# A change to a kernel

A Trainium2 kernel in raw Bass. Each change is traced through the code before it is run; then its result is given, and at the end why.

## The inputs

From the reference program:

~~~python
D_MODEL = 1024
BATCH = 1
SEQ = 512
DEPTH = 2
CHUNK = 64
N_META = 16
D_FF = 4 * D_MODEL
EPS = 1e-5
CONV_DIM = D_MODEL // 2
CONV_WIDTH = 31
POOL_DIM = D_MODEL // 2
POOL_WINDOWS = (2, 4, 8, 16)
POOL_GROUP = POOL_DIM // len(POOL_WINDOWS)
EVEN_IN = 2 * CONV_DIM + POOL_DIM
EVEN_MIX = CONV_DIM + POOL_DIM
GLA_HEADS = 4
GLA_DK = D_MODEL // 2
GLA_DV = D_MODEL
GLA_HK = GLA_DK // GLA_HEADS
GLA_HV = GLA_DV // GLA_HEADS
GLA_GATE_RANK = 16
GLA_GATE_NORM = 16.0
ODD_IN = 2 * GLA_DK + 2 * GLA_DV + GLA_GATE_RANK
N_EVEN = (DEPTH + 1) // 2
N_ODD = DEPTH // 2
kernel_name = "hybrid_conv_pool_gla_trunk"
_drawn_inputs = setup_inputs
def setup_inputs(seed: int = 0) -> dict:
    key = jax.random.key(seed)
    ks = jax.random.split(key, 21)
    f32 = jnp.float32
    nrm = lambda k, shape, scale: jax.random.normal(k, shape, f32) * scale
    return {
        "x": nrm(ks[0], (BATCH, SEQ, D_MODEL), 1.0),
        "meta_tokens": nrm(ks[1], (N_META, D_MODEL), 1.0),
        "mix_norm_g": 1.0 + nrm(ks[2], (DEPTH, D_MODEL), 0.02),
        "ffn_norm_g": 1.0 + nrm(ks[3], (DEPTH, D_MODEL), 0.02),
        "ffn_w1": nrm(ks[4], (DEPTH, D_MODEL, D_FF), D_MODEL ** -0.5),
        "ffn_w2": nrm(ks[5], (DEPTH, D_FF, D_MODEL), D_FF ** -0.5),
        "cp_w_in": nrm(ks[6], (N_EVEN, D_MODEL, EVEN_IN), D_MODEL ** -0.5),
        "cp_conv_w": nrm(ks[7], (N_EVEN, CONV_WIDTH, CONV_DIM), CONV_WIDTH ** -0.5),
        "cp_conv_b": nrm(ks[8], (N_EVEN, CONV_DIM), 0.02),
        "cp_ln_g": 1.0 + nrm(ks[9], (N_EVEN, CONV_DIM), 0.02),
        "cp_ln_b": nrm(ks[10], (N_EVEN, CONV_DIM), 0.02),
        "cp_pool_w": nrm(ks[11], (N_EVEN, len(POOL_WINDOWS), POOL_GROUP, POOL_GROUP), POOL_GROUP ** -0.5),
        "cp_pool_scale": 1.0 + nrm(ks[12], (N_EVEN, POOL_DIM), 0.02),
        "cp_w_out": nrm(ks[13], (N_EVEN, EVEN_MIX, D_MODEL), EVEN_MIX ** -0.5),
        "gla_w_in": nrm(ks[14], (N_ODD, D_MODEL, ODD_IN), D_MODEL ** -0.5),
        "gla_gate_w2": nrm(ks[15], (N_ODD, GLA_GATE_RANK, GLA_DK), GLA_GATE_RANK ** -0.5),
        "gla_gate_b": nrm(ks[16], (N_ODD, GLA_DK), 0.02),
        "gla_head_g": 1.0 + nrm(ks[17], (N_ODD, GLA_HV), 0.02),
        "gla_w_out": nrm(ks[18], (N_ODD, GLA_DV, D_MODEL), GLA_DV ** -0.5),
        "final_norm_g": 1.0 + nrm(ks[19], (D_MODEL,), 0.02),
    }
def setup_inputs(seed=0):
    import zlib
    import numpy as np
    out = dict(_drawn_inputs(seed))
    spreads = {}
    factors = {'cp_conv_b': 3.287,
     'cp_ln_g': 5.285,
     'cp_ln_b': 5.55,
     'cp_pool_scale': 4.45,
     'gla_gate_b': 8.0,
     'gla_head_g': 31.512,
     'final_norm_g': 8.083,
     'ffn_norm_g': 4.63}
    for name, (base, spread) in spreads.items():
        noise = np.random.default_rng([zlib.crc32(name.encode()), seed]).standard_normal(out[name].shape)
        drawn = base * np.exp(spread * noise) if base else spread * noise
        out[name] = __import__('jax').numpy.asarray(drawn.astype(out[name].dtype))
    for name, factor in factors.items():
        out[name] = (out[name] * factor).astype(out[name].dtype)
    return out
~~~

## The kernel

This version passes the check below. Parts that the changes do not touch are left out, as marked.

~~~python
from contextlib import ExitStack
import concourse.bass as bass
from concourse import mybir
F32 = mybir.dt.float32
F32R = mybir.dt.float32r
ALU = mybir.AluOpType
ACT = mybir.ActivationFunctionType
P = 128
EPS = 1e-5
META = 16
SEQ = 512
TOK = META + SEQ
D = 1024
KD = D // P
FF = 4 * D
FBLK = FF // D
CONV = 512
CT = CONV // P
# ... lines 19 to 21 left out
HEADS = 4
# ... lines 23 to 25 left out
HV = DV // HEADS
RANK = 16
LOW = 2 * META
STACK = 2 * LOW
# ... lines 30 to 32 left out
TT = SEQ // P
NS = 4
BANK = 512
# ... lines 36 to 39 left out
PE_TAPS = [(c, t) for c in SHIFTS for t in range(2 * SHIFTS[c] - 1)]
# ... lines 41 to 45 left out
V_MIX, V_FFN, V_FIN = 0, 2 * KD, 4 * KD
V_CB = V_FIN + KD
V_LG, V_LB, V_PS, V_GB = V_CB + CT, V_CB + 2 * CT, V_CB + 3 * CT, V_CB + 4 * CT
V_HG = V_GB + DK // P
NV = V_HG + HV // P
# ... lines 51 to 54 left out
B_V = B_F0 + 8 * FBLK
B_K, B_Q, B_G = B_V + 4, B_V + 6, B_V + 8
B_OUT1 = B_G + 4
B_F1 = B_OUT1 + 4
NB = B_F1 + 8 * FBLK
PAIRS = [KD // 2] * (2 * FBLK - 1) + [KD // 2 - 1]
PARTS = [4] * (2 * FBLK - 1) + [5]
HALF = TOK // 2
# ... lines 63 to 69 stand in the diff
GROUPS = [0]
for _b in range(NB):
    GROUPS.append(GROUPS[-1] + (4 if pair_block(_b) else 2))
FB_GROUPS = GROUPS[B_F0 + 8] - GROUPS[B_F0]
def group(n):
    return GROUPS[n // 2] + n % 2
def plan_slots():
# ... lines 77 to 86 left out
    def add(names):
        for n in names:
            slot[n] = len(slot)
    def ffn(layer, norm):
        for fb in range(FBLK):
# ... lines 92 to 101 left out
                        ("y", KD - 2, 1), ("tstat", 4, 1), ("y", KD - 1, 1))
    add(order)
    add(ffn(0, 1))
    add([("r",), ("v", 0, 0), ("tstat", 2), ("stat", 2), ("v", 0, 1), ("v", 0, 2), ("v", 0, 3), ("gate", 0),
# ... lines 106 to 114 stand in the diff
    add([("o", NCH - 1), ("g", KD - 2), ("hn", TT - 1), ("hb", TT - 1), ("g", KD - 1)])
    add(("out1", k) for k in range(KD))
    add(ffn(1, 3))
    return slot
SLOT = plan_slots()
# ... lines 120 to 147 left out
def build_trunk(nc, x, meta_tokens, mix_norm_g, ffn_norm_g, ffn_w1, ffn_w2, cp_w_in, cp_conv_w,
                cp_conv_b, cp_ln_g, cp_ln_b, cp_pool_w, cp_pool_scale, cp_w_out, gla_w_in,
                gla_gate_w2, gla_gate_b, gla_head_g, gla_w_out, final_norm_g, out):
    with ExitStack() as ctx:
        def sb(name, shape, dt=F32, stack=ctx):
            return stack.enter_context(nc.sbuf_tensor(name, shape, dt))
        def sem(name):
            return ctx.enter_context(nc.semaphore(name))
        ps = ctx.enter_context(nc.psum_tensor("ps", [P, NS, 2 * BANK], F32))
        h = sb("h", [P, KD, TOK])
        with ExitStack() as last:
# ... lines 159 to 167 stand in the diff
        rstd_tok = sb("rstd_tok", [P, TT + 1])
        std_head = sb("std_head", [P, HEADS])
        rstd_head = sb("rstd_head", [P, HEADS])
        raw = sb("raw", [P, 2, 2 * KD * P])
        w_hi = sb("w_hi", [P, 2, 2 * KD * P], F32R)
        w_lo = sb("w_lo", [P, 2, 2 * KD * P], F32R)
# ... lines 174 to 181 left out
        cw_rows = sb("cw_rows", [TAPS * CT, P])
        vec = sb("vec", [P, NV])
        cw = sb("cw", [P, TAPS * CT])
# ... lines 185 to 192 stand in the diff
                xmeta = sb("xmeta", [META, D], F32, start)
            a_hi = sb("a_hi", [P, KD, TOK], F32R, part)
            with ExitStack() as early:
                sb("below_pin", [P, PG, TOK], F32, early)
                pin = sb("pin", [P, PG, WMAX + TOK], F32, early)
            a_lo = sb("a_lo", [P, KD, TOK], F32R, part)
            sb("pin_end", [P, PG, WMAX], F32, part)
            with ExitStack() as mixer0:
# ... lines 201 to 207 left out
                x_phase = sb("x_phase", [P, 2, 2, (TAPS - 1 + TOK) // 2], F32, mixer0)
                cw_phase = sb("cw_phase", [P, 2, 2, (TAPS + 1) // 2, 2], F32, mixer0)
                cb_phase = sb("cb_phase", [P, 2, 2], F32, mixer0)
                ident_half = sb("ident_half", [P, PHASE], F32, mixer0)
                diag = sb("diag", [P, DIAGS, 2, PHASE], F32, mixer0)
                gw2_raw = sb("gw2_raw", [P, DK], F32, mixer0)
# ... lines 214 to 229 stand in the diff
            km = sb("km", [P, 2, STACK], F32, gla)
            dm = sb("dm", [P, HEADS, META], F32, gla)
        with ExitStack() as paired:
            c_hi = sb("c_hi", [P, 8, KD // 2, HALF], F32R, paired)
            c_lo = sb("c_lo", [P, 8, KD // 2, HALF], F32R, paired)
            s_sum = sb("s_sum", [P, 4, KD // 2, P], F32, paired)
# ... lines 236 to 243 stand in the diff
        work = [relu[:, 0, :], relu[:, 1, :], act2[:, 0, :], act2[:, 1, :]]
        conv_sum, centred_sq_sum = h_sq[:, 0, :], h_sq[:, 1, :]
        x_normed = h[:, :, :].rearrange("p k t -> p (k t)")[:, 0:TT * D].rearrange(
            "p (j d) -> p j d", d=D)
        meta_normed = relu[0:META, :, :].rearrange("p a t -> p (a t)")[:, 0:D]
# ... lines 249 to 270 left out
        filled_n = sem("filled")
        evac = [sem(f"evac{i}") for i in range(NS)]
        w_hi_ready = sem("w_hi_ready")
        w_lo_ready = sem("w_lo_ready")
        small_hi = sem("small_hi")
        small_lo = sem("small_lo")
        um_zeroed = sem("um_zeroed")
# ... lines 278 to 290 left out
        dve_step = sem("dve_step")
# ... lines 292 to 307 left out
        product_done = sem("product_done")
        seeded = sem("seeded")
        copied = sem("copied")
# ... lines 311 to 316 stand in the diff
        suffix_ready = sem("suffix_ready")
        decay_ready = sem("decay_ready")
        kscale_ready = sem("kscale_ready")
        r_ready = sem("r_ready")
        r_hi_ready = sem("r_hi_ready")
        r_parts_ready = sem("r_parts_ready")
# ... lines 323 to 334 left out
        def filled(eng, n):
            eng.wait_ge(filled_n, n + 1)
        def evacuated(eng, n):
            eng.wait_ge(evac[n % NS], n // NS + 1)
# ... lines 339 to 341 left out
        def diag_free(eng, i):
# ... lines 343 to 345 left out
            else:
                eng.wait_ge(diag_used, i + 1 - (c - 2))
        FULL = (0, TOK)
        FRAMES = (META, TOK)
        HALVES = [(META + SEQ // 2 * i, META + SEQ // 2 * (i + 1)) for i in range(2)]
        def pcols(tokens):
            return (C0, C0 + TOK) if tokens == FULL else (0, tokens[1] - tokens[0])
        def slot_ap(n, tokens=FULL, rows=P):
            a, b = pcols(tokens)
            return ps[0:rows, n % NS, a:b]
# ... lines 356 to 360 left out
        def w_view(t, n):
            b, j = divmod(n, 2)
            if B_OUTP <= b < B_F0 or B_V <= b < B_K:
                return half_view(t, n)
            if b == B_F1 + 8 * FBLK - 1 and j == 0:
# ... lines 366 to 372 stand in the diff
            order = [(E1, T1), (T2,), (O1, O2), (T3, T4)]
            if PARTS[FBLK * layer + fb] == 5:
# ... lines 375 to 385 stand in the diff
            else:
                filled(eng, pair_slot(layer, fb, p) + g - 2)
        def half_free(eng, n):
            b = n // 2
            first = B_F1 if b >= B_F1 else B_F0
            layer = int(first == B_F1)
            fb, i = divmod(n - 2 * first, 16)
            ffn = first <= b < first + 8 * FBLK
            if ffn and fb >= 1 and i < 4:
                pair_group_freed(eng, layer, fb - 1, KD // 2 - 1, i)
            elif ffn and i >= 8:
# ... lines 397 to 402 stand in the diff
            act = nc.scalar
            if n == 0:
                act.wait_ge(first_loaded, 16)
            else:
                act.wait_ge(raw_loaded[n // 2 % 2], raw_count(n // 2))
            half_free(act, n)
            act.activation(w_view(w_hi, n), half_view(raw, n), ACT.Copy).then_inc(w_hi_ready, 1)
        def split_lo(n):
            dve = nc.vector
            half_free(dve, n)
            dve.wait_ge(w_hi_ready, group(n) + 1)
            dve.tensor_tensor(w_view(w_lo, n), half_view(raw, n), w_view(w_hi, n).bitcast(F32),
                              ALU.subtract).then_inc(w_lo_ready, 1)
        def units_of(t, first, count):
            flat = t[:, :, :].rearrange("p b (u j n) -> p (b u) j n", j=KD // 2, n=P)
            return flat[:, first:first + count, :, :]
        def blocks_of(b, m, k, count=1):
            v = raw[:, b % 2, :].rearrange("p (j q n) -> p q j n", q=2, n=2 * P)
# ... lines 421 to 427 stand in the diff
        def pair_hi(layer, fb, p, g):
            act = nc.scalar
            b = pair_raw(layer, fb, p)
            if g in (1, 2):
                act.wait_ge(s_ready, 4 * pair_number(layer, fb, p) + g + 2)
            else:
                act.wait_ge(raw_loaded[b % 2], raw_count(b))
            pair_group_freed(act, layer, fb, p - 1, g)
            src, hi, _ = pair_group(layer, fb, p, g)
            act.activation(hi, src, ACT.Copy).then_inc(w_hi_ready, 1)
        def pair_lo(layer, fb, p, g):
            dve = nc.vector
            pair_group_freed(dve, layer, fb, p - 1, g)
            dve.wait_ge(w_hi_ready, GROUPS[pair_raw(layer, fb, p)] + g + 1)
            src, hi, lo = pair_group(layer, fb, p, g)
            dve.tensor_tensor(lo, src, hi.bitcast(F32), ALU.subtract).then_inc(w_lo_ready, 1)
        def pair_sums(layer, fb, p):
            dve = nc.vector
# ... lines 446 to 452 stand in the diff
            elif fb:
                dve.wait_ge(w_lo_ready, GROUPS[b - 5] + 3)
            dve.tensor_tensor(s1, a21, a22, ALU.add).then_inc(s_ready, 1)
            dve.tensor_tensor(s3, a11, a21, ALU.subtract).then_inc(s_ready, 1)
            dve.wait_ge(s_ready, n + 1)
            dve.tensor_tensor(s2, s1, a11, ALU.subtract).then_inc(s_ready, 1)
# ... lines 459 to 465 stand in the diff
        @block.sync
        def _(sp):
            x_v = x[0].rearrange("(j p) d -> p j d", p=P)
            def load_x(j):
                sp.dma_start(xin[:, j, :], x_v[:, j, :]).then_inc(x_loaded[j], 16)
            def reusable(b):
                if b >= 2:
                    sp.wait_ge(w_lo_ready, GROUPS[b - 1])
# ... lines 474 to 481 left out
            def load_glu(c):
                reusable(B_GLU + c)
                for j in range(2):
                    n = 2 * (B_GLU + c) + j
                    at = CONV * (1 - j) + P * c
# ... lines 487 to 503 left out
            at = V_FIN - 2 * KD
# ... lines 505 to 566 left out
        def _(act):
# ... lines 568 to 593 left out
            for j in range(TT):
# ... lines 595 to 598 left out
                act.activation(std_tok[:, j:j + 1], ms_tok[:, j:j + 1], ACT.Sqrt, bias=eps[:, :],
                               scale=1.0 / D).then_inc(x_std, 1)
# ... lines 601 to 749 left out
            def paired_ffn(layer, fb, tokens):
# ... lines 751 to 754 left out
                def seed(p):
                    z, _, _, x_bank = pair_parts(layer, fb, p)
                    act.wait_ge(product_done, 5 * pair_number(layer, fb, p) + 1)
                    act.activation(z, x_bank, ACT.Copy).then_inc(seeded, 1)
                for i in range(KD):
# ... lines 760 to 763 left out
                    count = KD // 2 * (FBLK * layer + fb) + j
# ... lines 765 to 769 left out
                    src = relu[:, i % 2, a:b].rearrange("p (t n) -> p t n", t=2)
# ... lines 771 to 796 left out
                for p in range(PAIRS[FBLK * layer + fb]):
                    q = pair_number(layer, fb, p)
                    _, y, low, x_bank = pair_parts(layer, fb, p)
                    kept = act2[:, p % 2, 0:2 * w].rearrange("p (t n) -> p t n", t=2)
                    def next_hi(g):
                        if p < PAIRS[FBLK * layer + fb] - 1:
                            pair_hi(layer, fb, p + 1, g)
                        elif fb < FBLK - 1:
                            split_hi(block + 16 + g)
                        elif layer == 0 and g < 2:
                            split_hi(2 * B_V + g)
                        elif layer == 1 and g in (0, 3):
                            split_hi(block + 14 + g // 3)
# ... lines 810 to 832 left out
            def result(k, n, tokens, t):
# ... lines 834 to 839 left out
                act.activation(relu[:, k % 2, a:b], h[:, k, a:b], ACT.Copy,
                               scale=vec[:, V_FIN + k:V_FIN + k + 1]).then_inc(hg_ready, 1)
# ... lines 842 to 845 left out
            def evac_v(b, t):
                cols = slice(256 * b, 256 * (b + 1))
                n = SLOT["v", b, t]
                filled(act, n)
                if t < TT:
                    act.activation(v_tok[:, t, cols], ps[:, n % NS, 0:256], ACT.Copy,
                                   scale=rstd_tok[:, t:t + 1]).then_inc(evac[n % NS], 1)
                else:
                    act.activation(v_meta[:, cols], ps[0:STACK, n % NS, 0:256], ACT.Copy)\
                       .then_inc(evac[n % NS], 1)
            def evac_block(b):
                for t in range(TT + 1):
                    evac_v(b, t)
            def gate_abs(hd):
                n = SLOT["gate", hd]
                filled(act, n)
                act.activation(decay[:, hd, :], slot_ap(n), ACT.Abs,
                               bias=vec[:, V_GB + hd:V_GB + hd + 1]).then_inc(abs_ready, 1)
            def split_v(b):
                for j in range(2):
                    split_hi(2 * (B_V + b) + 4 + j)
            n = SLOT["r",]
            filled(act, n)
            act.activation(r_raw, slot_ap(n, FULL, STACK), ACT.Copy).then_inc(evac[n % NS], 1)
            tstat()
            stat(2, FULL)
            act.wait_ge(um_zeroed, 1)
            act.activation(um_both[:, :, 0:META], u_hi[:, :, 0:META].bitcast(F32), ACT.Copy).then_inc(um_ready, 1)
# ... lines 874 to 880 left out
            act.activation(r_parts[0:STACK, :], r_normed, ACT.Copy).then_inc(r_hi_ready, 1)
            act.activation(r_parts[3 * LOW:3 * LOW + RANK, :], r_normed[0:RANK, :], ACT.Copy)\
               .then_inc(r_parts_ready, 1)
            evac_v(0, 2)
            evac_v(0, 3)
# ... lines 886 to 909 stand in the diff
                cols = slice(HK * hd, HK * (hd + 1))
                act.activation(k_tok[:, :, cols], ps[:, n % NS, 0:SEQ].rearrange("p (j d) -> p j d", d=HK),
# ... lines 912 to 924 stand in the diff
                act.activation(o[:, :, CHUNK * (c - 1):CHUNK * c],
                               ps[:, n % NS, 0:KD * CHUNK].rearrange("p (k t) -> p k t", t=CHUNK),
                               ACT.Copy).then_inc(evac[n % NS], 1)
# ... lines 928 to 934 left out
            def head_std(j):
                n = SLOT["hn", j]
                filled(act, n)
                act.activation(std_head[:, :], ps[:, n % NS, 0:HEADS], ACT.Sqrt, bias=eps[:, :])\
                   .then_inc(evac[n % NS], 1)
# ... lines 940 to 942 left out
            def round_o(n):
                k0, k1, a, b = GATE_PARTS[n]
                act.wait_ge(gated, n + 1)
                act.activation(gated_hi[:, k0:k1, a:b], gate[:, k0:k1, a:b], ACT.Copy).then_inc(o_hi_ready, 1)
# ... lines 947 to 978 left out
            def scale_result(i):
# ... lines 980 to 984 left out
                act.activation(y_tok[:, 2 * i, :], y_tok[:, 2 * i, :], ACT.Copy,
                               scale=rstd_tok[:, 2 * i:2 * i + 1]).then_inc(act_out, 1)
# ... lines 987 to 996 left out
        def _(dve):
            V = nc.vector
            steps = [0]
            def step(ins):
                ins.then_inc(dve_step, 1)
                steps[0] += 1
                dve.wait_ge(dve_step, steps[0])
# ... lines 1004 to 1045 left out
            for i, t in enumerate((0, TT, 1, 2, 3)):
# ... lines 1047 to 1050 left out
                src, dst = (xmeta[:, :], meta_normed) if t == TT else (xin[:, t, :], x_normed[:, t, :])
# ... lines 1052 to 1066 left out
            for k in range(KD):
                n = SLOT["x", k // 2]
                dve.wait_ge(u_hi_ready, k + 1)
                ins = V.scalar_tensor_tensor(out=u_lo[:, k, META:],
# ... lines 1071 to 1222 left out
            def paired_ffn(layer, fb, tokens):
# ... lines 1224 to 1227 left out
                for i in range(KD):
# ... lines 1229 to 1231 left out
                    count = KD // 2 * (FBLK * layer + fb) + j
# ... lines 1233 to 1252 left out
                    else:
# ... lines 1254 to 1258 left out
                        dve.wait_ge(t_ready, 3 * count + 2)
# ... lines 1260 to 1268 left out
                for p in range(PAIRS[FBLK * layer + fb]):
                    q = pair_number(layer, fb, p)
                    n = pair_slot(layer, fb, p)
                    kept = act2[:, p % 2, 0:2 * w].rearrange("p (t n) -> p t n", t=2)
                    late = h[:, 2 * p:2 * p + 2, a + w:b]
                    def next_lo(g):
                        if p < PAIRS[FBLK * layer + fb] - 1:
                            pair_lo(layer, fb, p + 1, g)
                        elif fb < FBLK - 1:
                            split_lo(block + 16 + g)
                        elif layer == 0 and g < 2:
                            split_lo(2 * B_V + g)
                        elif layer == 1 and g in (0, 3):
                            split_lo(block + 14 + g // 3)
                    def add_pair(m):
                        filled(dve, n + m)
                        V.tensor_tensor(h[:, 2 * p + m, a:b], h[:, 2 * p + m, a:b],
                                        ps[:, (n + m) % NS, BANK - w:BANK + w], ALU.add)\
                         .then_inc(evac[(n + m) % NS], 1)
# ... lines 1288 to 1290 left out
                    dve.wait_ge(copied, 2 * q + 2)
                    V.tensor_tensor(late, late, kept, ALU.add).then_inc(late_added, 1)
                    tile_done(2 * p - 1)
                    if layer == 1 and fb == FBLK - 1 and p == PAIRS[FBLK * layer + fb] - 1:
                        copy_y(0)
                    next_lo(0)
                    next_lo(1)
                    dve.wait_ge(late_added, q + 1)
                    add_pair(0)
                    next_lo(2)
                    add_pair(1)
                    next_lo(3)
                if fb == FBLK - 1:
                    if layer == 0:
                        rest_of_u(2, KD - 2, FULL)
                        rest_of_u(2, KD - 1, FULL)
# ... lines 1307 to 1317 left out
            def copy_y(i):
                n = SLOT["y", i]
                filled(dve, n)
                for k in (2 * i, 2 * i + 1):
                    at = BANK * (k % 2)
                    last = V.tensor_copy(y_tok[:, :, P * k:P * (k + 1)],
                                         ps[:, n % NS, at:at + SEQ].rearrange("p (j d) -> p j d", d=P))
                last.then_inc(evac[n % NS], 1)
            ffn_all(0, FULL)
            V.memset(um_both[:, :, :].bitcast(F32), 0.0).then_inc(um_zeroed, 1)
            evacuated(dve, SLOT["tstat", 2])
            V.memset(km[:, :, :], 0.0).then_inc(um_zeroed, 1)
            V.reciprocal(rstd_tok[:, 0:TT], std_tok[:, 0:TT]).then_inc(rstd_tok_ready, 1)
            V.memset(r_parts[STACK:, :].bitcast(F32), 0.0).then_inc(dve_step, 1)
            V.memset(mask, 1.0).then_inc(dve_step, 1)
            steps[0] += 2
            dve.wait_ge(dve_step, steps[0])
            V.memset(mask[:, META::CHUNK], 0.0).then_inc(dve_step, 1)
# ... lines 1336 to 1338 left out
            V.tensor_tensor(r_normed, r_raw, rstd[0:STACK, :], ALU.mult).then_inc(r_ready, 1)
            dve.wait_ge(r_hi_ready, 1)
            V.tensor_tensor(r_parts[STACK:STACK + RANK, :], r_normed[0:RANK, :],
                            r_parts[0:RANK, :].bitcast(F32), ALU.subtract).then_inc(r_parts_ready, 1)
            def split_v(b):
                for j in range(2):
                    split_lo(2 * (B_V + b) + 4 + j)
            for hd in range(HEADS):
                n = SLOT["gate", hd]
# ... lines 1348 to 1355 stand in the diff
                evacuated(dve, SLOT["gate", hd])
                ld, cum = logd[:, hd, :], decay[:, hd, :]
                step(V.tensor_tensor(ld, ld, cum, ALU.subtract))
                step(V.tensor_tensor_scan(cum, mask, ld, 0.0, ALU.mult, ALU.add))
                V.tensor_tensor(ld[:, 0:META], cum[:, META - 1:META].to_broadcast([P, META]),
                                cum[:, 0:META], ALU.subtract)
                cf = cum[:, META:].rearrange("p (c t) -> p c t", t=CHUNK)
# ... lines 1363 to 1391 stand in the diff
                kv = ps[:, n % NS, :].rearrange("p (h v) -> p h v", h=HEADS)
                if c == 0:
                    V.tensor_copy(state[:, 0, :, :], kv).then_inc(evac[n % NS], 1)
                    return
                evacuated(dve, SLOT["kv", c - 1])
# ... lines 1397 to 1400 left out
                last.then_inc(evac[n % NS], 1)
            for hd in range(HEADS):
                n = SLOT["q", hd]
                filled(dve, n)
                V.scalar_tensor_tensor(out=q[:, hd, :], in0=slot_ap(n, FRAMES), scalar=HK ** -0.5,
                                       in1=rstd[:, META:], op0=ALU.mult, op1=ALU.mult)\
                 .then_inc(evac[n % NS], 1)
# ... lines 1408 to 1422 left out
            def head_norm(j):
# ... lines 1424 to 1427 left out
                for m in range(HV // P):
                    part = o[:, m::HV // P, P * j:P * (j + 1)]
                    last = V.scalar_tensor_tensor(out=part, in0=part, scalar=vec[:, V_HG + m:V_HG + m + 1],
                                                  in1=r, op0=ALU.mult, op1=ALU.mult)
                last.then_inc(evac[n % NS], 1)
# ... lines 1433 to 1517 left out
        def _(pe):
            mm = nc.tensor.matmul
            def start_slot(n):
                if n >= NS:
                    evacuated(pe, n - NS)
# ... lines 1523 to 1554 left out
            def project(n, w, tokens, before=None, middle=None, at=KD // 2):
                pe.wait_ge(w_lo_ready, group(w) + 1)
                exact(n, whalf(w), u, KD, tokens, before, middle=middle, at=at)
# ... lines 1558 to 1684 left out
            def paired_ffn(layer, fb, tokens):
# ... lines 1686 to 1693 left out
                for p in range(PAIRS[FBLK * layer + fb]):
                    q = pair_number(layer, fb, p)
                    n = pair_slot(layer, fb, p)
                    groups = GROUPS[pair_raw(layer, fb, p)]
                    z, y, low, x_bank = pair_parts(layer, fb, p)
                    def product(bank, unit, part, fresh):
                        hi, lo = units_of(w_hi, unit, 1), units_of(w_lo, unit, 1)
                        for j in range(KD // 2):
                            if p == 0:
                                pe.wait_ge(part_lo_ready, part_count(layer, fb, j) + part_order(layer, fb, part))
                            r_hi, r_lo = c_hi[:, part, j, 0:w], c_lo[:, part, j, 0:w]
                            for m, (l, r) in enumerate(((hi, r_lo), (hi, r_hi), (lo, r_hi))):
                                last = mm(bank, l[:, 0, j, :], r, start=(fresh and j == 0 and m == 0),
                                          stop=(j == KD // 2 - 1 and m == 2), skip_group_check=not fresh)
                        return last
# ... lines 1709 to 1760 left out
            def v_tile(b, t, k):
                n, a = SLOT["v", b, t], META + P * t
                hi, lo = u_hi[:, k, a:a + P], u_lo[:, k, a:a + P]
# ... lines 1764 to 1781 left out
            def project_v(b, t):
                n = SLOT["v", b, t]
                pe.wait_ge(w_lo_ready, GROUPS[B_V + b + 1])
# ... lines 1785 to 1795 left out
                last.then_inc(filled_n, 1)
# ... lines 1797 to 1801 left out
            pe.wait_ge(r_parts_ready, 2)
# ... lines 1803 to 1811 left out
            def flip_k(hd):
                n = SLOT["kt", hd]
                start_slot(n)
                evacuated(pe, SLOT["k", hd])
                kd = relu[:, hd % 2, :]
# ... lines 1817 to 1824 stand in the diff
                n = SLOT["kv", c]
                start_slot(n)
                if c == 0:
                    for hd in range(HEADS):
                        evacuated(pe, SLOT["kt", hd])
# ... lines 1830 to 1838 left out
                last.then_inc(filled_n, 1)
            def chunk_o(c):
# ... lines 1841 to 1852 left out
                last.then_inc(filled_n, 1)
            def head_square_sum(j):
# ... lines 1855 to 1860 left out
                last.then_inc(filled_n, 1)
            def head_spread(j):
                n = SLOT["hb", j]
                start_slot(n)
# ... lines 1865 to 1876 stand in the diff
            chunk_o(1)
            for i in range(KD - 2):
                project(SLOT["g", i], 2 * B_G + i, FRAMES,
                        middle=(lambda: head_square_sum(i // 2)) if i % 2 else None)
# ... lines 1881 to 1887 left out
            def gated_wait(k):
                pe.wait_ge(o_lo_ready, max(n for n, part in enumerate(GATE_PARTS)
                                           if part[0] <= k < part[1]) + 1)
            for k in range(KD):
                w = 2 * B_OUT1 + k
                pe.wait_ge(w_lo_ready, group(w) + 1)
# ... lines 1894 to 1898 left out
            def flip_half(k, i):
# ... lines 1900 to 1902 left out
                for j in range(2):
                    at = HALVES[i][0] + P * j
                    last = flip(ps[:, n % NS, P * j:P * (j + 1)], relu[:, k % 2, at:at + P])
                last.then_inc(filled_n, 1)
            def tstat_half(i):
# ... lines 1908 to 1910 left out
                for j in range(2):
                    at = HALVES[i][0] + P * j
                    last = mm(ps[:, n % NS, j:j + 1], sq_sum[:, at:at + P], ones_d[:, 0:1], start=True,
                              stop=True)
                last.then_inc(filled_n, 1)
# ... lines 1916 to 1947 left out
~~~

## The check

Each version is built for the chip and then run in the instruction-level simulator with its race detector on. The run must end, and the outputs must be finite and agree with the reference within bounds. A version can fail by a data race, a semaphore race, a deadlock, NaN or inf, wrong values, a read of memory that it has not written, or a refusal by the build. The simulator fills memory that was never written with NaN and refuses most reads of bytes that still belong to an earlier tile.

## Change 1, to the kernel above

~~~diff
--- before.py
+++ after.py
@@ -63,7 +63,11 @@
 E1, T1, T2, O1, O2, T3, T4, E2 = range(8)
 U_A11, U_A12, U_S1, U_S2, U_S3, U_S4, U_A22 = range(7)
 UNIT = KD // 2 * P
+KEYS = 2
+K_PAIRS = HEADS // 2
 def pair_block(b):
+    if B_K <= b < B_Q:
+        return True
     first = B_F1 if b >= B_F1 else B_F0
     fb, r = divmod(b - first, 8)
     return 0 <= fb < FBLK and 4 <= r < 4 + PAIRS[FBLK * (first == B_F1) + fb]
@@ -106,9 +110,8 @@
          ("gate", 1), ("v", 0, TT), ("gate", 2), ("gate", 3)])
     for b in range(1, 4):
         add(("v", b, t) for t in range(TT + 1))
-    for h in range(HEADS):
-        add([("k", h)] + ([("kt", h - 1)] if h else []))
-    add([("q", 0), ("kt", HEADS - 1), ("q", 1), ("kv", 0), ("q", 2), ("kv", 1), ("q", 3), ("kv", 2),
+    add(("k", h) for h in range(HEADS))
+    add([("kt", 0), ("kt", 1), ("q", 0), ("kt", 2), ("kt", 3), ("q", 1), ("kv", 0), ("q", 2), ("kv", 1), ("q", 3), ("kv", 2),
          ("o", 1)])
     for i in range(KD - 2):
         add([("hn", i // 2)] * (i % 2) + [("g", i), ("o", i + 2), ("kv", i + 3)] + [("hb", i // 2)] * (i % 2))
@@ -159,9 +162,10 @@
             y_tok = sb("y_tok", [P, TT, D], F32, last)
         u_hi = sb("u_hi", [P, KD, TOK], F32R)
         u_lo = sb("u_lo", [P, KD, TOK], F32R)
-        h_sq = sb("h_sq", [P, 2, TOK])
-        sq_sum = sb("sq_sum", [P, TOK])
-        std = sb("std", [P, TOK])
+        stats = sb("stats", [P, 4, TOK])
+        h_sq, sq_sum, std = stats[:, 0:2, :], stats[:, 2, :], stats[:, 3, :]
+        key_sums = stats[:, :, :].rearrange("p a t -> p (a t)")[:, 0:4 * UNIT].rearrange(
+            "p (s j n) -> p s j n", s=4, n=P)
         rstd = sb("rstd", [P, TOK])
         ms_tok = sb("ms_tok", [P, TT + 1])
         std_tok = sb("std_tok", [P, TT + 1])
@@ -185,8 +189,9 @@
         gw2 = sb("gw2", [P, DK], F32R)
         rw = sb("rw", [P, KD * RANK])
         rw_both = sb("rw_both", [P, KD, STACK], F32R)
-        relu = sb("relu", [P, 2, TOK])
-        act2 = sb("act2", [P, 2, TOK])
+        temp = sb("temp", [P, 4, TOK])
+        relu, act2 = temp[:, 0:2, :], temp[:, 2:4, :]
+        key_parts = temp[:, :, :].rearrange("p a (t n) -> p (a t) n", t=2)
         with ExitStack() as part:
             with ExitStack() as start:
                 xin = sb("xin", [P, TT, D], F32, start)
@@ -214,16 +219,22 @@
         with ExitStack() as gla:
             v_tok = sb("v_tok", [P, TT, DV], F32, gla)
             v_meta = sb("v_meta", [STACK, DV], F32, gla)
+            with ExitStack() as gate_logs:
+                logd = sb("logd", [P, HEADS, TOK], F32, gate_logs)
             k_tok = sb("k_tok", [P, TT, DK], F32, gla)
             k_meta = sb("k_meta", [STACK, DK], F32, gla)
             decay = sb("decay", [P, HEADS, TOK], F32, gla)
             with ExitStack() as gate_rows:
                 r_parts = sb("r_parts", [P, TOK], F32R, gate_rows)
+            with ExitStack() as key_input:
+                t_hi = sb("t_hi", [P, 4, KD // 2, HALF], F32R, key_input)
+                t_lo = sb("t_lo", [P, 4, KD // 2, HALF], F32R, key_input)
             with ExitStack() as gated_parts:
                 gated_lo = sb("gated_lo", [P, KD, SEQ], F32R, gated_parts)
                 gated_hi = sb("gated_hi", [P, KD, SEQ], F32R, gated_parts)
             gate = sb("gate", [P, KD, SEQ], F32, gla)
             o = sb("o", [P, KD, SEQ], F32, gla)
+            sb("t_lo_end", [P, 2 * (4 * KD * HALF // 2 - KD * SEQ)], F32, gla)
             state = sb("state", [P, 2, HEADS, HV], F32, gla)
             etot = sb("etot", [P, HEADS, NCH], F32, gla)
             um_both = sb("um_both", [P, KD, STACK], F32R, gla)
@@ -236,8 +247,6 @@
             parts8 = sb("parts8", [P, 8, HALF], F32, paired)
         q = decay[:, :, META:]
         mask = state[:, 0, :, :].rearrange("p h v -> p (h v)")[:, 0:TOK]
-        logd = o[:, :, :].rearrange("p k t -> p (k t)")[:, 0:HEADS * TOK].rearrange(
-            "p (h t) -> p h t", h=HEADS)
         o_sq = relu[:, :, :].rearrange("p a t -> p (a t)")[:, 0:KD * P].rearrange(
             "p (m h t) -> p m h t", m=HV // P, h=HEADS)
         r_raw, r_normed = act2[0:STACK, 0, :], relu[0:STACK, 0, :]
@@ -311,6 +320,10 @@
         late_added = sem("late_added")
         c_hi_ready = sem("c_hi_ready")
         c_lo_ready = sem("c_lo_ready")
+        u_copied = sem("u_copied")
+        u_summed = sem("u_summed")
+        t_hi_ready = sem("t_hi_ready")
+        t_lo_ready = sem("t_lo_ready")
         abs_ready = sem("abs_ready")
         gexp_ready = sem("gexp_ready")
         softplus_ready = sem("softplus_ready")
@@ -366,7 +379,9 @@
                 return t[:, 0, 0:KD * P].rearrange("p (k n) -> p k n", k=KD)
             return t[:, b % 2, KD * P * j:KD * P * (j + 1)].rearrange("p (k n) -> p k n", k=KD)
         def pair_number(layer, fb, p):
-            return sum(PAIRS[:FBLK * layer + fb]) + p
+            if layer == KEYS:
+                return sum(PAIRS[:FBLK]) + p
+            return sum(PAIRS[:FBLK * layer + fb]) + K_PAIRS * layer + p
         def part_count(layer, fb, j):
             return sum(PARTS[:FBLK * layer + fb]) * (KD // 2) + PARTS[FBLK * layer + fb] * j
         def part_order(layer, fb, part):
@@ -375,11 +390,19 @@
                 order.insert(1, (E2,))
             return 1 + [part in names for names in order].index(True)
         def pair_slot(layer, fb, p):
+            if layer == KEYS:
+                return SLOT["k", 2 * p]
             return SLOT["ffn", layer, fb, KD + 2 * p]
         def pair_raw(layer, fb, p):
+            if layer == KEYS:
+                return B_K + p
             return (B_F1 if layer else B_F0) + 8 * fb + 4 + p
+        def pair_sum(layer, first, count):
+            return (key_sums if layer == KEYS else s_sum)[:, first:first + count, :, :]
         def pair_group_freed(eng, layer, fb, p, g):
-            if p < 0:
+            if p < 0 and layer == KEYS:
+                filled(eng, SLOT["v", 2 + g // 2, TT])
+            elif p < 0:
                 filled(eng, SLOT["ffn", layer, fb, KD // 2 + g])
             elif g < 2:
                 eng.wait_ge(product_done, 5 * pair_number(layer, fb, p) + (4, 3)[g])
@@ -397,6 +420,8 @@
                 pair_group_freed(eng, layer, fb, PAIRS[FBLK * layer + fb] - 1, (0, 3)[i - 14])
             elif b in (B_V, B_V + 1):
                 pair_group_freed(eng, 0, FBLK - 1, KD // 2 - 1, (0, 3)[b - B_V])
+            elif b in (B_Q, B_Q + 1):
+                pair_group_freed(eng, KEYS, 0, K_PAIRS - 1, n - 2 * B_Q)
             elif n >= 4:
                 filled(eng, half_freed(n))
         def split_hi(n):
@@ -421,7 +446,7 @@
             return v[:, k:k + count, :, P * m:P * (m + 1)]
         def pair_group(layer, fb, p, g):
             b = pair_raw(layer, fb, p)
-            src = (lambda: blocks_of(b, 0, 0, 2), lambda: s_sum[:, 0:2, :, :], lambda: s_sum[:, 2:4, :, :],
+            src = (lambda: blocks_of(b, 0, 0, 2), lambda: pair_sum(layer, 0, 2), lambda: pair_sum(layer, 2, 2),
                    lambda: blocks_of(b, 1, 1))[g]()
             first, count = ((U_A11, 2), (U_S1, 2), (U_S3, 2), (U_A22, 1))[g]
             return src, units_of(w_hi, first, count), units_of(w_lo, first, count)
@@ -446,7 +471,7 @@
             b = pair_raw(layer, fb, p)
             n = 4 * pair_number(layer, fb, p)
             a11, a12, a21, a22 = (blocks_of(b, m, k) for m in range(2) for k in range(2))
-            s1, s2, s3, s4 = (s_sum[:, i:i + 1, :, :] for i in range(4))
+            s1, s2, s3, s4 = (pair_sum(layer, i, 1) for i in range(4))
             dve.wait_ge(raw_loaded[b % 2], raw_count(b))
             if p:
                 dve.wait_ge(w_lo_ready, GROUPS[b - 1] + 3)
@@ -459,7 +484,7 @@
             dve.wait_ge(s_ready, n + 3)
             dve.tensor_tensor(s4, a12, s2, ALU.subtract).then_inc(s_ready, 1)
         def pair_parts(layer, fb, p):
-            n, w = pair_slot(layer, fb, p), HALF if layer == 0 else SEQ // 2
+            n, w = pair_slot(layer, fb, p), SEQ // 2 if layer == 1 else HALF
             bank = lambda s, i: ps[:, s % NS, BANK - w:BANK] if i == 0 else ps[:, s % NS, BANK:BANK + w]
             return bank(n, 0), bank(n, 1), bank(n + 1, 0), bank(n + 1, 1)
         block = ctx.enter_context(nc.Block())
@@ -886,24 +911,56 @@
             gate_abs(0)
             gate_abs(1)
             evac_v(0, TT)
+            def copy_u(j):
+                if j:
+                    act.wait_ge(u_summed, 2 * j)
+                else:
+                    act.wait_ge(r_parts_ready, 2)
+                for k, dst in ((2 * j, key_parts[:, E1::E2 - E1, :]), (2 * j + 1, key_parts[:, O1:O2 + 1, :])):
+                    g = V_MIX + KD + k
+                    last = act.activation(dst, h[:, k, :].rearrange("p (t n) -> p t n", t=2), ACT.Copy,
+                                          scale=vec[:, g:g + 1])
+                last.then_inc(u_copied, 1)
+            def round_t(j):
+                for i, first in enumerate((T1, T3)):
+                    act.wait_ge(u_summed, 2 * j + i + 1)
+                    act.activation(t_hi[:, 2 * i:2 * i + 2, j, :], key_parts[:, first:first + 2, :], ACT.Copy)\
+                       .then_inc(t_hi_ready, 1)
             gate_abs(2)
             gate_abs(3)
             split_v(0)
+            copy_u(0)
             act.wait_ge(abs_ready, HEADS)
             act.activation(decay[:, :, :], decay[:, :, :], ACT.Exp, scale=-1.0).then_inc(gexp_ready, 1)
+            round_t(0)
             act.wait_ge(gexp_ready, 1)
             act.activation(decay[:, :, :], decay[:, :, :], ACT.Ln, bias=1.0).then_inc(softplus_ready, 1)
             evac_block(1)
             split_v(1)
-            evac_block(2)
-            split_v(2)
+            evac_v(2, 0)
+            copy_u(1)
+            for t in range(1, TT):
+                evac_v(2, t)
+            round_t(1)
+            evac_v(2, TT)
+            pair_hi(KEYS, 0, 0, 0)
+            pair_hi(KEYS, 0, 0, 1)
+            copy_u(2)
             for hd in range(HEADS):
                 act.wait_ge(suffix_ready, hd + 1)
                 act.activation(etot[:, hd, :], decay[:, hd, META - 1::CHUNK], ACT.Exp, scale=1.0 / GATE_NORM)
                 act.activation(logd[:, hd, :], logd[:, hd, :], ACT.Exp, scale=1.0 / GATE_NORM)\
                    .then_inc(decay_ready, 1)
-            evac_block(3)
-            split_v(3)
+            evac_v(3, 0)
+            round_t(2)
+            evac_v(3, 1)
+            copy_u(3)
+            evac_v(3, 2)
+            round_t(3)
+            evac_v(3, 3)
+            evac_v(3, TT)
+            pair_hi(KEYS, 0, 0, 2)
+            pair_hi(KEYS, 0, 0, 3)
             def evac_kt(hd):
                 n = SLOT["kt", hd]
                 filled(act, n)
@@ -912,13 +969,35 @@
                                ACT.Copy)
                 act.activation(k_meta[:, cols], ps[0:STACK, n % NS, BANK:BANK + HK], ACT.Copy)\
                    .then_inc(evac[n % NS], 1)
-            for hd in range(HEADS):
-                split_hi(2 * B_K + hd + 4)
-                if hd:
-                    evac_kt(hd - 1)
-            evac_kt(HEADS - 1)
-            for hd in range(HEADS):
-                split_hi(2 * B_Q + hd + 4)
+            for p in range(K_PAIRS):
+                done = pair_number(KEYS, 0, p)
+                z, y, low, x_bank = pair_parts(KEYS, 0, p)
+                kept = act2[:, p % 2, :].rearrange("p (t n) -> p t n", t=2)
+                def next_hi(g):
+                    if p < K_PAIRS - 1:
+                        pair_hi(KEYS, 0, p + 1, g)
+                    else:
+                        split_hi(2 * B_Q + g)
+                act.wait_ge(product_done, 5 * done + 1)
+                act.activation(z, x_bank, ACT.Copy).then_inc(seeded, 1)
+                act.wait_ge(t_lo_ready, KD)
+                act.wait_ge(product_done, 5 * done + 2)
+                act.activation(kept[:, 1, :], y, ACT.Copy).then_inc(copied, 1)
+                act.wait_ge(product_done, 5 * done + 3)
+                act.activation(kept[:, 0, :], x_bank, ACT.Copy).then_inc(copied, 1)
+                next_hi(0)
+                act.wait_ge(product_done, 5 * done + 5)
+                act.activation(low, x_bank, ACT.Copy).then_inc(seeded, 1)
+                next_hi(1)
+                next_hi(2)
+                next_hi(3)
+            evac_kt(0)
+            evac_kt(1)
+            split_hi(2 * B_G)
+            evac_kt(2)
+            evac_kt(3)
+            for hd in range(1, HEADS):
+                split_hi(2 * B_G + hd)
             def evac_o(c):
                 n = SLOT["o", c]
                 filled(act, n)
@@ -1348,8 +1427,25 @@
                 dve.wait_ge(abs_ready, hd + 1)
                 V.tensor_scalar(logd[:, hd, :], slot_ap(n), vec[:, V_GB + hd:V_GB + hd + 1], 0.0,
                                 ALU.add, ALU.min).then_inc(evac[n % NS], 1)
+            def sum_u(j):
+                e1, t1, t2, o1, o2, t3, t4, e2 = (key_parts[:, i, :] for i in range(8))
+                dve.wait_ge(u_copied, j + 1)
+                if j:
+                    dve.wait_ge(t_lo_ready, 2 * j)
+                step(V.tensor_tensor(t1, e2, e1, ALU.subtract))
+                V.tensor_tensor(t2, o2, t1, ALU.subtract).then_inc(u_summed, 1)
+                V.tensor_tensor(t3, o2, e2, ALU.subtract)
+                dve.wait_ge(u_summed, 2 * j + 1)
+                V.tensor_tensor(t4, o1, t2, ALU.subtract).then_inc(u_summed, 1)
+            def rest_of_t(j):
+                for i, first in enumerate((T1, T3)):
+                    dve.wait_ge(t_hi_ready, 2 * j + i + 1)
+                    V.tensor_tensor(t_lo[:, 2 * i:2 * i + 2, j, :], key_parts[:, first:first + 2, :],
+                                    t_hi[:, 2 * i:2 * i + 2, j, :].bitcast(F32), ALU.subtract)\
+                     .then_inc(t_lo_ready, 1)
             split_v(0)
-            split_v(1)
+            sum_u(0)
+            rest_of_t(0)
             dve.wait_ge(softplus_ready, 1)
             dve.wait_ge(dve_step, steps[0])
             for hd in range(HEADS):
@@ -1363,29 +1459,56 @@
                 V.tensor_tensor(ld[:, META:].rearrange("p (c t) -> p c t", t=CHUNK),
                                 cf[:, :, CHUNK - 1:CHUNK].to_broadcast([P, NCH - 1, CHUNK]), cf,
                                 ALU.subtract).then_inc(suffix_ready, 1)
-            split_v(2)
+            split_v(1)
+            sum_u(1)
+            rest_of_t(1)
+            pair_sums(KEYS, 0, 0)
+            pair_lo(KEYS, 0, 0, 0)
+            pair_lo(KEYS, 0, 0, 1)
+            sum_u(2)
             for hd in range(HEADS):
                 dve.wait_ge(decay_ready, hd + 1)
                 V.tensor_tensor(decay[:, hd, :], logd[:, hd, :], rstd[:, :], ALU.mult).then_inc(kscale_ready, 1)
-            split_v(3)
+            rest_of_t(2)
+            sum_u(3)
+            rest_of_t(3)
+            pair_lo(KEYS, 0, 0, 2)
+            pair_lo(KEYS, 0, 0, 3)
             dve.wait_ge(kscale_ready, HEADS)
             V.tensor_tensor(dm[:, :, :], decay[:, :, 0:META],
                             rstd[:, None, 0:META].to_broadcast([P, HEADS, META]), ALU.mult).then_inc(dve_step, 1)
             steps[0] += 1
-            for hd in range(HEADS):
-                n = SLOT["k", hd]
-                filled(dve, n)
-                if hd >= 2:
-                    filled(dve, SLOT["kt", hd - 2])
-                V.tensor_tensor(relu[:, hd % 2, META:], slot_ap(n)[:, META:], decay[:, hd, META:], ALU.mult)
-                if hd == 0:
-                    dve.wait_ge(um_zeroed, 2)
-                    dve.wait_ge(dve_step, steps[0])
-                both = km[:, hd % 2, :].rearrange("p (a t) -> p a t", a=2)[:, :, 0:META]
-                V.tensor_tensor(both, slot_ap(n)[:, None, 0:META].to_broadcast([P, 2, META]),
-                                dm[:, hd, None, :].to_broadcast([P, 2, META]), ALU.mult)\
-                 .then_inc(evac[n % NS], 1)
-                split_lo(2 * B_K + hd + 4)
+            for p in range(K_PAIRS):
+                done = pair_number(KEYS, 0, p)
+                kept = act2[:, p % 2, :].rearrange("p (t n) -> p t n", t=2)
+                def next_lo(g):
+                    if p < K_PAIRS - 1:
+                        pair_lo(KEYS, 0, p + 1, g)
+                    else:
+                        split_lo(2 * B_Q + g)
+                def keys_out(m):
+                    hd, n = 2 * p + m, pair_slot(KEYS, 0, p) + m
+                    filled(dve, n)
+                    dve.wait_ge(copied, 2 * done + 2)
+                    step(V.tensor_tensor(kept[:, m, :], kept[:, m, :], ps[:, n % NS, BANK:BANK + HALF], ALU.add))
+                    if hd >= 2:
+                        filled(dve, SLOT["kt", hd - 2])
+                    V.tensor_tensor(relu[:, m, META:HALF], slot_ap(n)[:, META:HALF], decay[:, hd, META:HALF], ALU.mult)
+                    V.tensor_tensor(relu[:, m, HALF:], kept[:, m, :], decay[:, hd, HALF:], ALU.mult)
+                    if hd == 0:
+                        dve.wait_ge(um_zeroed, 2)
+                    both = km[:, m, :].rearrange("p (a t) -> p a t", a=2)[:, :, 0:META]
+                    V.tensor_tensor(both, slot_ap(n)[:, None, 0:META].to_broadcast([P, 2, META]),
+                                    dm[:, hd, None, :].to_broadcast([P, 2, META]), ALU.mult)\
+                     .then_inc(evac[n % NS], 1)
+                if p < K_PAIRS - 1:
+                    pair_sums(KEYS, 0, p + 1)
+                next_lo(0)
+                next_lo(1)
+                keys_out(0)
+                next_lo(2)
+                keys_out(1)
+                next_lo(3)
             def update_state(c):
                 n = SLOT["kv", c]
                 filled(dve, n)
@@ -1817,8 +1940,42 @@
                 for j in range(TT):
                     flip(ps[:, n % NS, P * j:P * (j + 1)], kd[:, META + P * j:META + P * (j + 1)])
                 flip(ps[0:STACK, n % NS, BANK:BANK + P], km[:, hd % 2, :]).then_inc(filled_n, 1)
-            def project_k(hd):
-                project(SLOT["k", hd], 2 * B_K + hd, FULL)
+            def paired_k(p):
+                q = pair_number(KEYS, 0, p)
+                n = pair_slot(KEYS, 0, p)
+                groups = GROUPS[pair_raw(KEYS, 0, p)]
+                z, y, low, x_bank = pair_parts(KEYS, 0, p)
+                def input_part(part, j):
+                    if part in (T1, T2, T3, T4):
+                        i = (T1, T2, T3, T4).index(part)
+                        pe.wait_ge(t_lo_ready, 2 * j + i // 2 + 1)
+                        return t_hi[:, i, j, :], t_lo[:, i, j, :]
+                    k, at = 2 * j + (part in (O1, O2)), HALF * (part in (E2, O2))
+                    return u_hi[:, k, at:at + HALF], u_lo[:, k, at:at + HALF]
+                def product(bank, unit, part, fresh):
+                    hi, lo = units_of(w_hi, unit, 1), units_of(w_lo, unit, 1)
+                    for j in range(KD // 2):
+                        r_hi, r_lo = input_part(part, j)
+                        for m, (l, r) in enumerate(((hi, r_lo), (hi, r_hi), (lo, r_hi))):
+                            last = mm(bank, l[:, 0, j, :], r, start=(fresh and j == 0 and m == 0),
+                                      stop=(j == KD // 2 - 1 and m == 2), skip_group_check=not fresh)
+                    return last
+                start_slot(n)
+                start_slot(n + 1)
+                pe.wait_ge(w_lo_ready, groups + 1)
+                product(x_bank, U_A11, E1, True).then_inc(product_done, 1)
+                pe.wait_ge(w_lo_ready, groups + 2)
+                product(y, U_S1, T1, True).then_inc(product_done, 1)
+                pe.wait_ge(seeded, 2 * q + 1)
+                product(x_bank, U_S2, T2, False).then_inc(product_done, 1)
+                product(z, U_A12, O1, False).then_inc(product_done, 1)
+                pe.wait_ge(copied, 2 * q + 2)
+                pe.wait_ge(w_lo_ready, groups + 3)
+                product(x_bank, U_S3, T3, False).then_inc(product_done, 1)
+                product(y, U_S4, O2, False).then_inc(filled_n, 1)
+                pe.wait_ge(w_lo_ready, groups + 4)
+                pe.wait_ge(seeded, 2 * q + 2)
+                product(low, U_A22, T4, False).then_inc(filled_n, 1)
             def project_q(hd):
                 project(SLOT["q", hd], 2 * B_Q + hd, FRAMES)
             def chunk_kv(c):
@@ -1865,12 +2022,13 @@
                 pe.wait_ge(diag_set, j + 1)
                 mm(ps[:, n % NS, 0:SEQ], ones_1[:, :], head_diag.rearrange("p h t -> p (h t)"),
                    start=True, stop=True).then_inc(filled_n, 1)
-            for hd in range(HEADS):
-                project_k(hd)
-                if hd:
-                    flip_k(hd - 1)
+            for p in range(K_PAIRS):
+                paired_k(p)
+            flip_k(0)
+            flip_k(1)
             project_q(0)
-            flip_k(HEADS - 1)
+            flip_k(2)
+            flip_k(3)
             for c in range(3):
                 project_q(c + 1)
                 chunk_kv(c)
~~~

### Trace

1. Hunks in order.
- Constants: KEYS = 2 and K_PAIRS = 2. `pair_block` is true for B_K and B_K+1, so each has 4 groups.
- Slots: k0..k3 become adjacent, then kt0, kt1, q0, kt2, kt3, q1, kv0.
- SBUF: `stats` holds h_sq, sq_sum and std, and gives key_sums. `temp` holds relu and act2, and gives key_parts.
- GLA region: logd lies under k_tok/k_meta, t_hi/t_lo lie under gate/o, and a pad follows.
- Four semaphores are added. `pair_number`, `pair_slot`, `pair_raw`, `pair_group_freed` and `half_free` are extended. `pair_sum` is new, and `pair_parts` uses w = 264 for KEYS.
- ScalarE: copy_u, round_t, paired copies, a new evac_kt order and splits of B_G.
- VectorE: sum_u, rest_of_t, pair_sums and keys_out.
- TensorE: paired_k, and flips in a new order.

2. Do the slot list and the PE order agree? PE runs paired_k(0), paired_k(1), flip 0, flip 1, q0, flip 2, flip 3, q1, kv0. The list reads k0 k1 k2 k3 kt0 kt1 q0 kt2 kt3 q1 kv0. They agree. With NS = 4, kt0 reuses k0's slot, kt1 k1's, q0 k2's, kt2 k3's and kt3 kt0's.

3. Can this deadlock? VectorE's keys_out for hd = 2 waits `filled(dve, SLOT["kt", 0])`. Flip 0 needs only k0 evacuated, which keys_out(0) of p = 0 supplies. Hd = 3 waits kt1, which needs k1. Flip 3 needs kt0 evacuated, and ScalarE runs `evac_kt(0)` after its pair copies and splits of B_Q. Those splits wait on products of paired_k(1), which do not need kt0. `split_hi(2 * B_G)` sits between evac_kt(1) and evac_kt(2); `half_freed` is left out, but if it names q0, q0 needs only k2's evacuation. No cycle appears.

4. Are the counts continuous? `pair_number(KEYS,0,0)` = sum(PAIRS[:4]) = 16 and the next is 17. Layer 1 starts at 16 + 2 = 18. Product_done rises by 5 over the printed pair pieces: paired_k increments after A11, S1, S2, A12 and S3. Seeded and copied rise by 2 each. ScalarE waits 5q+1, 5q+2, 5q+3 and 5q+5 in product order. This closes.

5. Memory, offsets from the start of gla. V_tok 16384 + v_meta 4096 puts logd at 20480, ending at 28928. K_tok ends at 28672, k_meta at 30720 and decay at 39168. So logd is clear of decay. K_tok is written only after a flip, which follows keys_out, which follows the kscale reads of logd. T_hi starts at 39168 and t_lo ends at 39168 + 33792 = 72960. Gate and o end at 71936, and the pad is 2·(4224−4096) = 256 floats, so state starts at 72960. T_hi shares bytes with r_parts. The first write is round_t(0), behind gate_abs(3), whose `filled(act, n)` for gate 3 follows PE's last gate product. It closes there.

6. Do key_parts race with their readers? Halves are E1=0, T1=1, T2=2, O1=3, O2=4, T3=5, T4=6, E2=7. The slice `E1::E2 - E1` is 0 and 7. Copy_u(0) waits `r_parts_ready, 2`, after the reads of r_normed. Copy_u(1) waits u_summed 2, from t4 of sum_u(0), the last of that block on the in-order VectorE queue. Sum_u(1) waits t_lo_ready 2, which implies both roundings are over. The T1-to-T2 dependency goes through `step`, and T2-to-T4 through u_summed. For j = 3 the waits are 6 and 6. ScalarE overwrites half 5 with kept only after `act.wait_ge(t_lo_ready, KD)`, 8 = 4·2 increments. Closed.

7. Is the algebra right? T1 = E2−E1, T2 = O2−T1, T3 = O2−E2, T4 = O1−T2. x = A11·E1 + S2·T2. Head 0, first half is A11·E1 + A12·O1 (z). Its second half is x + S1·T1 + S4·O2: y plus kept[0]. Head 1, first half is x + S3·T3 + A22·T4 (low). Its second half is that x_bank plus kept[1] = S1·T1. Correct, provided z and low truly accumulate on their seeds. The loading layout of the K blocks is left out and is not guessed at.

8. Do z and low accumulate? ScalarE writes the seed: `act.activation(z, x_bank, ACT.Copy)`. PE then runs `product(z, U_A12, O1, False)`, with every start false. The Trainium skill's PSUM page states that ScalarE writes neither set nor clear has_written, and that a matmul without first_mm adds where the bit is set and overwrites where it is clear. So the bits must be set by the preceding matmuls in the same bank.

For KEYS, z is `ps[:, s % NS, BANK - w:BANK]` = columns 248..511 of bank 0 of slot n. Low is the same columns of slot n+1. Paired_k puts start=True only on x_bank and y, both in columns 512..775, which is the other bank. Nothing in paired_k touches bank 0's bits first.

9. Which matmuls used bank 0 last? Slots before k0 are v(3,0), v(3,1), v(3,2), v(3,3), v(3,TT). Four back from k0 is v(3,1), from k1 v(3,2), from k2 v(3,3), from k3 v(3,TT). The v result is 256 wide: `ps[:, n % NS, 0:256]`. Its opening matmul lies in lines left out, but a fresh v sum over stale data needs first_mm. That clears the bits of the whole 2 KiB bank, and the v products then set only columns 0..255.

So for columns 256..511 the bits are clear when paired_k starts. At j = 0, m = 0 of A12·O1 (hi by r_lo), these 256 columns are overwritten and their bits set; later matmuls add. The A11·E1 seed is lost there. Only columns 248..255, tokens 0..7, keep it.

10. Could the FFN's working pairs contradict this? Layer 0's pairs follow FULL results, placed at C0 onwards; layer 1 (w = 256, z at 256..511) follows FRAMES results in 0..511. Both leave z's columns with set bits. The old K path used `project` with its own start. A K pair after v is the new adjacency, and the printed paired_k has no priming.

For pair 1, k2 and k3 have v(3,3) and v(3,TT) as their last users. V(3,TT) writes only rows 0:STACK = 64, so in k3 the bits of the upper quadrants come from an older v tile of that slot, again 256 wide at most. Low's seed is lost in 256..511 in both pairs.

11. What is the size of the loss? For heads 0 and 2, tokens 8..263 of k hold only A12·O1, without half of the contraction. For heads 1 and 3, the same tokens hold only A22·T4, without x. All values are finite, since the overwrite stores ordinary products. They pass through keys_out `relu[:, m, META:HALF]` and km into k_tok and k_meta, the kv state and the chunk outputs. Head normalisation cannot undo a wrong direction, and gla_head_g is scaled by 31.512.

12. Remaining places. Key_sums covers h_sq, sq_sum and part of std (2048 of 2112 floats). Pair_sums(KEYS,0,0) comes after VectorE's `evacuated(dve, SLOT["tstat", 2])` and after rstd was formed for r_normed. Pair 1's sums wait `GROUPS[b - 1] + 3`, after both readers of S3/S4. In keys_out, kept is read after copied 2q+2, and the add is behind `step`. Slots n and n+1 are different banks, so PE's low product does not collide with reads of slot n. No race or illegal operand is found.

13. Weighing. Synchronisation, addresses and algebra close. The failing point is deterministic on every schedule: seeds in z and low sit on clear bits in columns 256..511, because the v tiles before them covered only 0..255. The chip and a simulator that follows the bits overwrite them silently. The forecast is finite but wrong outputs. The remaining doubt is the unseen start flags of the v products.

Verdict before the run: it gives wrong values (chance of passing: 7 in 100).

### Result

The version deadlocked.

~~~text
DeadlockException: Deadlock detected!
simulate(): machine quiescent with 41 timeline(s) still parked — deadlock:
  core 0 I-11518: parked on SemWait { wait: SyncWait { sync_type: semaphore, id: 128, ant_name: Some("w_lo_ready"), wait_mode: sem_ge_imm, wait_value: Some(167), wait_reg: None }, receive_overhead_ns: 29 }
  core 0 I-1
~~~

## Trying a fix

`w_lo_ready` reaches 166 and the first printed waiter needs 167; the second is cut. With B_F0 likely 10, `GROUPS` puts layer 1's first paired block at 160..164, so 167 is `groups + 3` of its pair 1. VectorE stops just before that third split: `paired_ffn` for pair 0 splits groups 1 and 2, then waits `late_added, q + 1`. The changed `pair_number` makes q 18, so it wants 19, but layer 0 gave 16 and this pair one: 17. The two key pairs consume `kept` without incrementing. One increment per key pair keeps every pair-numbered wait right, left-out ones likely included. The seed loss of steps 8 to 10 lies behind it, so `z` and `low` get a start write too.

~~~diff
--- before.py
+++ after.py
@@ -1495,5 +1495,7 @@
                         filled(dve, SLOT["kt", hd - 2])
                     V.tensor_tensor(relu[:, m, META:HALF], slot_ap(n)[:, META:HALF], decay[:, hd, META:HALF], ALU.mult)
-                    V.tensor_tensor(relu[:, m, HALF:], kept[:, m, :], decay[:, hd, HALF:], ALU.mult)
+                    last = V.tensor_tensor(relu[:, m, HALF:], kept[:, m, :], decay[:, hd, HALF:], ALU.mult)
+                    if m:
+                        last.then_inc(late_added, 1)
                     if hd == 0:
                         dve.wait_ge(um_zeroed, 2)
@@ -1964,4 +1966,6 @@
                 start_slot(n + 1)
                 pe.wait_ge(w_lo_ready, groups + 1)
+                for bank in (z, low):
+                    mm(bank, units_of(w_hi, U_A11, 1)[:, 0, 0, :], u_hi[:, 0, 0:HALF], start=True, stop=True)
                 product(x_bank, U_A11, E1, True).then_inc(product_done, 1)
                 pe.wait_ge(w_lo_ready, groups + 2)
~~~

The key pairs bring `late_added` to 18, and layer 1's first pair makes the awaited 19. The start writes set the bits over all columns of `z` and `low`; they precede the product that releases each seed, so the copy replaces their data and later products add. They add no semaphore count and read only operands the next product reads. The remaining risk is a left-out count of `late_added` that does not follow `pair_number`, or a late fault the deadlock hid. Chance of passing: 83 in 100.

The patched version passed the check.

The run confirms that both hunks together pass; the patched version was not run on a chip. Neither hunk was tested alone, so the start writes are not proven necessary. The printed part of the message shows no wait on `late_added`. That wait follows from the printed code, and of the two hunks only the first adds a semaphore increment, so only it can have lifted the hang. The patch cures the hang with real increments and keeps the whole change, at the cost of two extra matmuls per key pair. Taking `K_PAIRS * layer` off the printed `late_added` wait would serve that wait too. B_F0 = 10, and with it the place of 167, is inferred from left-out lines.

## Why change 1 failed

A wait for a count computed from a shared number is met only if the increments that can come before it reach that count. So each unit that the number counts must raise the semaphore, or other work before the wait must supply its increments, or the wait must leave that unit out. The rule comes from the code. Before the change only FFN pairs took numbers, and each raised `late_added`, so layer 1 began at 16 and its first wait of 17 was met. A chip would hang as well, since nothing else in VectorE's queue before the wait supplies the two missing increments.

The seeds in `z` and `low` are a separate fault, which no run showed. Its rule is the PSUM page's, as step 8 applies it.

The trace in hindsight. Step 4 went wrong. It computed "Layer 1 starts at 16 + 2 = 18", then checked only `product_done`, `seeded` and `copied`, which the key pairs do raise. It never listed every user of `pair_number`, such as the FFN wait on `late_added`. Step 3 sought a deadlock only among the key slots, so step 13 closed synchronisation falsely.

Steps 8 to 11 hold under the PSUM page's rule, given an opening start in the v products. The patched version adds a `start=True` matmul over `z` and `low`, which sets their bits, so it does not have that fault. No run showed the wrong values, because the hang comes first.

To carry over. When new work is inserted into a shared numbering, list every wait derived from that number, including waits in unchanged code far below the edit. Check for each that the new work raises its semaphore or that the wait does not count the new work.
